# A change to a kernel

A Trainium2 kernel in Tile. Each change is traced through the code before it is run; then its result is given, and at the end why.

## The inputs

From the reference program:

~~~python
D_MODEL = 1024
BATCH = 1
SEQ = 2048
DEPTH = 1
CHUNK = 64
D_MIX = 2 * D_MODEL
SSD_WIDTH = D_MIX // 2
SSD_HEAD_DIM = 64
SSD_HEADS = SSD_WIDTH // SSD_HEAD_DIM
SSD_GROUPS = 2
SSD_STATE = 128
SSD_CONV = 4
SSD_XBC = SSD_WIDTH + 2 * SSD_GROUPS * SSD_STATE
ML_WIDTH = D_MIX - SSD_WIDTH
ML_HEADS = 8
ML_HEAD_DIM = ML_WIDTH // ML_HEADS
ML_CONV = 4
IN_COLS = (SSD_WIDTH + SSD_XBC + SSD_HEADS) + (4 * ML_WIDTH + 2 * ML_HEADS)
MOE_GROUPS = 4
EXPERTS_PER_GROUP = 8
N_EXPERTS = MOE_GROUPS * EXPERTS_PER_GROUP
TOP_K = 2
D_EXPERT = D_MODEL // 2
EPS = 1e-6
STAB_INIT = -1e30
kernel_name = "hybrid_ssd_mlstm_hiermoe_block"
_drawn_inputs = setup_inputs
def setup_inputs(seed: int = 0) -> dict:
    key = jax.random.key(seed)
    ks = jax.random.split(key, 26)
    nrm = lambda k, s, sc: jax.random.normal(k, s, jnp.float32) * sc
    dt0 = jnp.exp(jax.random.uniform(ks[6], (DEPTH, SSD_HEADS), jnp.float32, math.log(1e-3), math.log(1e-1)))
    return {
        "x": jax.random.normal(ks[0], (BATCH, SEQ, D_MODEL), jnp.float32),
        "norm1_w": 1.0 + nrm(ks[1], (DEPTH, D_MODEL), 0.02),
        "w_in": nrm(ks[2], (DEPTH, D_MODEL, IN_COLS), D_MODEL ** -0.5),
        "ssd_conv_w": nrm(ks[3], (DEPTH, SSD_CONV, SSD_XBC), SSD_CONV ** -0.5),
        "ssd_conv_b": nrm(ks[4], (DEPTH, SSD_XBC), 0.02),
        "ssd_dt_bias": dt0 + jnp.log(-jnp.expm1(-dt0)),
        "ssd_a_log": jnp.log(jax.random.uniform(ks[5], (DEPTH, SSD_HEADS), jnp.float32, 1.0, 16.0)),
        "ssd_d": 1.0 + nrm(ks[7], (DEPTH, SSD_HEADS), 0.1),
        "ssd_norm_w": 1.0 + nrm(ks[8], (DEPTH, SSD_WIDTH), 0.02),
        "ml_conv_w": nrm(ks[9], (DEPTH, ML_CONV, 2 * ML_WIDTH), ML_CONV ** -0.5),
        "ml_conv_b": nrm(ks[10], (DEPTH, 2 * ML_WIDTH), 0.02),
        "ml_i_bias": nrm(ks[11], (DEPTH, ML_HEADS), 0.1),
        "ml_f_bias": 3.0 + 3.0 * jax.random.uniform(ks[12], (DEPTH, ML_HEADS), jnp.float32),
        "ml_norm_w": 1.0 + nrm(ks[13], (DEPTH, ML_WIDTH), 0.02),
        "w_out": nrm(ks[14], (DEPTH, D_MIX, D_MODEL), D_MIX ** -0.5),
        "norm2_w": 1.0 + nrm(ks[15], (DEPTH, D_MODEL), 0.02),
        "router_g_w": nrm(ks[16], (DEPTH, D_MODEL, MOE_GROUPS), D_MODEL ** -0.5),
        "router_g_b": nrm(ks[17], (DEPTH, MOE_GROUPS), 0.01),
        "router_e_w": nrm(ks[18], (DEPTH, D_MODEL, N_EXPERTS), D_MODEL ** -0.5),
        "router_e_b": nrm(ks[19], (DEPTH, N_EXPERTS), 0.01),
        "exp_w_gate": nrm(ks[20], (DEPTH, N_EXPERTS, D_MODEL, D_EXPERT), D_MODEL ** -0.5),
        "exp_w_up": nrm(ks[21], (DEPTH, N_EXPERTS, D_MODEL, D_EXPERT), D_MODEL ** -0.5),
        "exp_w_down": nrm(ks[22], (DEPTH, N_EXPERTS, D_EXPERT, D_MODEL), D_EXPERT ** -0.5),
        "norm_f_w": 1.0 + nrm(ks[23], (D_MODEL,), 0.02),
    }
def setup_inputs(seed=0):
    import zlib
    import numpy as np
    out = dict(_drawn_inputs(seed))
    spreads = {}
    factors = {'ssd_norm_w': 10.332,
     'ml_conv_b': 4.011,
     'ml_i_bias': 64.0,
     'ml_norm_w': 16.059,
     'router_g_b': 28.155,
     'router_e_b': 19.045,
     'norm_f_w': 8.469,
     'norm2_w': 4.923}
    for name, (base, spread) in spreads.items():
        noise = np.random.default_rng([zlib.crc32(name.encode()), seed]).standard_normal(out[name].shape)
        drawn = base * np.exp(spread * noise) if base else spread * noise
        out[name] = __import__('jax').numpy.asarray(drawn.astype(out[name].dtype))
    for name, factor in factors.items():
        out[name] = (out[name] * factor).astype(out[name].dtype)
    return out
~~~

## The kernel

This version passes the check below. Parts that the changes do not touch are left out, as marked.

~~~python
from contextlib import ExitStack
from itertools import chain, islice
import concourse.bass as bass
import concourse.tile as tile
from concourse import mybir
from concourse._compat import with_exitstack
F32 = mybir.dt.float32
F32R = mybir.dt.float32r
I32 = mybir.dt.int32
U32 = mybir.dt.uint32
AF = mybir.ActivationFunctionType
OP = mybir.AluOpType
PSUM = bass.MemoryType.PSUM
DRAM = bass.MemoryType.DRAM
D = 1024
S = 2048
T = 512
NB = S // T
L = 128
NC = T // L
KD = D // 128
SH = 16
MH = 8
NE = 32
ASIDE = (4, 5, 6, 7, 24, 25, 26, 27)
NG = 4
FE = 512
EPS = 1e-6
NEG = -1e30
Z0, X0, B0, DT0, Q0, K0, V0, O0, I0 = 0, 1024, 2048, 2560, 2576, 3600, 4624, 5648, 6672
KSCALE = 128 ** -0.5
# ... lines 32 to 37 stand in the diff
def bc(ap, shape):
    return ap.to_broadcast(shape)
@with_exitstack
def hybrid_block_kernel(ctx, tc, x, norm1_w, w_in, ssd_conv_w, ssd_conv_b, ssd_dt_bias, ssd_a_log,
                        ssd_d, ssd_norm_w, ml_conv_w, ml_conv_b, ml_i_bias, ml_f_bias, ml_norm_w,
                        w_out, norm2_w, router_g_w, router_g_b, router_e_w, router_e_b,
                        exp_w_gate, exp_w_up, exp_w_down, norm_f_w, out, nblk=NB, dbg=None):
    nc = tc.nc
    V, A, G, PE = nc.vector, nc.scalar, nc.gpsimd, nc.tensor
    dbg = dbg or {}
    consts = ctx.enter_context(tc.tile_pool(name="consts", bufs=1))
    dram = ctx.enter_context(tc.tile_pool(name="dram", bufs=1, space=DRAM))
    x1d = dram.tile([S, D], F32, name="x1d")
    rx, mx = ExitStack(), ExitStack()
    rt = rx.enter_context(tc.tile_pool(name="rt", bufs=1, side="right"))
    ps_s = ctx.enter_context(tc.tile_pool(name="ps_s", bufs=2, space=PSUM))
    ps_y = ctx.enter_context(tc.tile_pool(name="ps_y", bufs=2, space=PSUM))
    pers = mx.enter_context(tc.tile_pool(name="pers", bufs=1))
    hp = mx.enter_context(tc.tile_pool(name="hp", bufs=2))
    ring = mx.enter_context(tc.tile_pool(name="ring", bufs=6))
    blk = mx.enter_context(tc.tile_pool(name="blk", bufs=1))
    gcol = mx.enter_context(tc.tile_pool(name="gcol", bufs=2))
    wp = mx.enter_context(tc.tile_pool(name="wp", bufs=2))
    tmp = mx.enter_context(tc.tile_pool(name="tmp", bufs=2))
    ps_acc = mx.enter_context(tc.tile_pool(name="ps_acc", bufs=4, space=PSUM))
    def sc(shape, name):
        return ps_s.tile(shape, F32, name=name, tag="sc")
    def x_load(b):
        xt = []
        for i in range(4):
            if i % 2 == 0:
                xi = ring.tile([128, 2, D], F32, name="xi", tag="ring")
            nc.sync.dma_start(xi[:, i % 2, :], x[b * T + i * 128:b * T + i * 128 + 128, :])
            xt.append(xi[:, i % 2, :])
        return xt
    x0 = x_load(0)
    it = tmp.tile([128, 128], I32, name="it", tag="ta")
# ... lines 75 to 90 stand in the diff
    eio = consts.tile([128, NE], F32, name="eio")
    G.iota(eio, pattern=[[1, NE]], base=0, channel_multiplier=0, allow_small_or_imprecise_dtypes=True)
    gio = consts.tile([128, NE], F32, name="gio")
    G.iota(gio, pattern=[[1, NG], [0, NE // NG]], base=0, channel_multiplier=0,
           allow_small_or_imprecise_dtypes=True)
    tio = consts.tile([128, S // 128], F32, name="tio")
    G.iota(tio, pattern=[[128, S // 128]], base=0, channel_multiplier=1, allow_small_or_imprecise_dtypes=True)
    lst = dram.tile([NE * S, 8], I32, name="lst")
    ohs = consts.tile([128, NE], F32, name="ohs")
# ... lines 100 to 110 stand in the diff
    CW_S, CW_M, CB_S, CB_M, N1, NS, NM, N2 = 0, 48, 112, 124, 140, 148, 156, 164
    if True:
        rows = tmp.tile([128, 2, 128], F32, name="rows", tag="th", bufs=3)
        V.memset(rows, 0.0)
        def prow(at, src, n):
            r, j = at % 124, at // 124
            G.dma_start(rows[r:r + n, j, :], src)
        prow(CW_S, ssd_conv_w.rearrange("k (t p) -> (k t) p", p=128), 48)
        prow(CW_M, ml_conv_w.rearrange("k (t p) -> (k t) p", p=128), 64)
        prow(CB_S, ssd_conv_b.rearrange("o (t p) -> (o t) p", p=128), 12)
        prow(CB_M, ml_conv_b.rearrange("o (t p) -> (o t) p", p=128), 16)
        prow(N1, norm1_w.rearrange("o (t p) -> (o t) p", p=128), 8)
        prow(NS, ssd_norm_w.rearrange("o (t p) -> (o t) p", p=128), 8)
        prow(NM, ml_norm_w.rearrange("o (t p) -> (o t) p", p=128), 8)
        prow(N2, norm2_w.rearrange("o (t p) -> (o t) p", p=128), 8)
        for j, w in ((0, 124), (1, 48)):
            pp = sc([128, 128], "pp")
            PE.transpose(pp[:, :w], rows[:w, j, :], ident[:w, :w])
            V.tensor_copy(pcol[:, j * 124:j * 124 + w], pp[:, :w])
        V.tensor_scalar(pcol[:, 0:N1], pcol[:, 0:N1], 0.5, None, op0=OP.mult)
        V.tensor_scalar(pcol[:, NM:NM + 8], pcol[:, NM:NM + 8], 0.5, None, op0=OP.mult)
        def brow(dst, src):
            nc.sync.dma_start(dst, src.to_broadcast([128, src.shape[1]]))
        brow(gb[:, 0:16], ssd_dt_bias)
        brow(gb[:, 16:24], ml_i_bias)
        brow(gb[:, 24:32], ml_f_bias)
        brow(dco, ssd_d)
        brow(coef[:, 0:16], ssd_a_log)
        A.activation(coef[:, 0:16], coef[:, 0:16], AF.Exp)
        V.memset(coef[:, 16:24], 1.0)
        V.tensor_scalar(coef, coef, -1.0, None, op0=OP.mult)
        wgr = tmp.tile([128, KD, 32], F32, name="wgr", tag="cacc")
        w3 = w_in.rearrange("(k p) c -> p k c", p=128)
        nc.sync.dma_start(wgr[:, :, 0:16], w3[:, :, DT0:DT0 + 16])
        nc.sync.dma_start(wgr[:, :, 16:32], w3[:, :, I0:I0 + 16])
        for k in range(KD):
            n1 = pcol[:, N1 + k:N1 + k + 1]
            A.activation(wg[:, k, 0:32], wgr[:, k, :], AF.Copy, scale=n1)
            V.scalar_tensor_tensor(wg[:, k, 32:64], wgr[:, k, :], n1, wg[:, k, 0:32].bitcast(F32), op0=OP.mult,
# ... lines 150 to 154 left out
        for k in range(KD):
# ... lines 156 to 158 left out
        V.tensor_scalar(s, v.bitcast(I32), 1, None, op0=OP.arith_shift_right)
# ... lines 160 to 172 left out
    def rsqrt(pool, o, v, n):
        for _ in rsqrt_steps(pool, o, v, n):
            pass
    hist = pers.tile([128, 28, 3], F32, name="hist")
    G.memset(hist, 0.0)
    st = pers.tile([128, 2, T], F32, name="st")
    G.memset(st, 0.0)
    cst = pers.tile([128, MH, 129], F32, name="cst")
    G.memset(cst, 0.0)
    mlast = pers.tile([8, 1], F32, name="mlast")
# ... lines 183 to 185 left out
    br1 = pers.tile([128, T], F32R, name="br1")
    V.tensor_copy(br1, zro)
    br2 = pers.tile([64, T], F32R, name="br2")
    V.tensor_copy(br2, zro[0:64])
    def split(hi, lo, src, w=None):
# ... lines 191 to 197 left out
    def wpieces(w, r0, nk, c0, scale=None):
        for kp in range(nk // 2):
            raw = wp.tile([128, 2, T], F32, name="raw", tag="raw")
            a = r0 + kp * 256
            loads.append(nc.sync.dma_start(raw, w[a:a + 256, c0:c0 + T].rearrange("(k p) c -> p k c", p=128)))
# ... lines 203 to 208 left out
    def accs():
        return [ps_acc.tile([128, T], F32, name="acc", tag="acc") for _ in range(4)]
    def product(kind, w, r0, nk, c0, src, scale=None, side=iter(())):
        acc = accs()
        ps = wpieces(w, r0, nk, c0, scale)
        for k0 in range(0, nk, 2):
            two = [next(ps), next(ps)]
            for i in range(4):
# ... lines 217 to 226 left out
                with tc.issue_after(mm.ins):
                    next(side, None)
# ... lines 229 to 249 left out
        V.scalar_tensor_tensor(dest, t, 1.0, a, op0=OP.add, op1=OP.mult)
    def spaced(steps, first, every=1):
        for _ in range(first):
            yield
        for _ in steps:
            for _ in range(every):
                yield
    def whole(steps):
        for _ in steps:
            pass
    def h_prep(xt, hs):
# ... lines 261 to 263 left out
        two = [[hp.tile([128, 4, T], F32R, name=n, tag=n) for n in ("hh", "hl")] for q in range(2)]
        hs += [[t[:, k % 4, :] for t in two[k // 4]] for k in range(KD)]
        for i in range(4):
            junk = tmp.tile([128, T], F32, name="junk", tag="th", bufs=3)
            for n in range(2):
                A.activation(junk, xt[i][:, n * T:n * T + T], AF.Square, accum_out=ssq[:, i, n:n + 1])
        V.tensor_tensor(sst, ssq[:, :, 0], ssq[:, :, 1], op=OP.add)
        V.tensor_scalar(sst, sst, 1.0 / D, EPS, op0=OP.mult, op1=OP.add)
# ... lines 272 to 285 left out
    def gates1(hs, to):
        gp = ps_y.tile([64, T], F32, name="gp", tag="py")
        for k in range(KD):
            for n in range(2):
                PE.matmul(gp, wg[:, k, :], hs[k][n], start=k + n == 0, stop=k + n == KD)
# ... lines 291 to 295 left out
        for c in range(NC):
            PE.matmul(gt[:, c, :], gs[:, c * L:c * L + L], selg, start=True, stop=True)
        yield
        gg = gcol.tile([128, NC, 32], F32, name="gg")
        V.tensor_tensor(gg, gt, bc(gb[:, None, :], [128, NC, 32]), op=OP.add)
# ... lines 301 to 305 left out
        A.activation(sy, sy, AF.Exp, scale=-1.0)
        sd = rt.tile([128, NC, 24], F32, name="sd")
        V.tensor_scalar(sd, sy, 2.0, None, op0=OP.add)
        V.reciprocal(sd, sd)
        V.tensor_tensor(sy, sy, sd, op=OP.mult)
        V.tensor_tensor(sd, sy, sy, op=OP.mult)
        sq = rt.tile([128, NC, 24], F32, name="sq")
        V.tensor_scalar(sq, sd, 1.0 / 17, None, op0=OP.mult)
        for d in (15, 13, 11, 9, 7, 5, 3):
            V.scalar_tensor_tensor(sq, sq, 1.0 / d, sd, op0=OP.add, op1=OP.mult)
        V.scalar_tensor_tensor(sq, sq, 1.0, sy, op0=OP.add, op1=OP.mult)
        V.tensor_scalar(sa, sa, 0.0, None, op0=OP.max)
        dt = gcol.tile([128, NC, 24], F32, name="dt")
        V.scalar_tensor_tensor(dt, sq, 2.0, sa, op0=OP.mult, op1=OP.add)
        ad = gcol.tile([128, NC, 24], F32, name="ad")
        V.tensor_tensor(ad, dt, bc(coef[:, None, :], [128, NC, 24]), op=OP.mult)
        to += [gg, dt, ad]
    def gates2(gg, dt, ad, to):
        cp = sc([128, 2, NC * 24], "cp")
        adf = ad.rearrange("p c h -> p (c h)")
        PE.matmul(cp[:, 0, :], tri, adf, start=True, stop=True)
# ... lines 327 to 331 left out
        eacs = gcol.tile([128, NC, SH], F32, name="eacs")
        A.activation(eacs, cum[:, :, 0:16], AF.Exp)
        etot = gcol.tile([128, NC, SH], F32, name="etot")
        A.activation(etot, tot[:, :, 0:16], AF.Exp)
        dec = gcol.tile([128, NC, SH], F32, name="dec")
# ... lines 337 to 373 left out
    def route_half(n, x1, r, alloc):
# ... lines 375 to 379 left out
        for i in range(5):
            if i < 4:
                junk = alloc([128, T], F32, name="junk", tag="th", bufs=3)
                A.activation(junk, x1[:, i, n * T:n * T + T], AF.Square, accum_out=r["s2"][:, i, n:n + 1])
# ... lines 384 to 397 left out
    def route(b, r):
        sq = rt.tile([128, 4], F32, name="rsq")
# ... lines 400 to 402 left out
        V.tensor_tensor(sq, r["s2"][:, :, 0], r["s2"][:, :, 1], op=OP.add)
        V.tensor_scalar(sq, sq, 1.0 / D, EPS, op0=OP.mult, op1=OP.add)
        rsqrt(rt, r2, sq, 4)
# ... lines 406 to 418 left out
        V.tensor_reduce(pg, ge, axis=mybir.AxisListType.X, op=OP.add)
        V.reciprocal(pg, pg)
        em = rt.tile([128, 4, NE], F32, name="em", tag="em")
        V.tensor_tensor(em, bc(gio[:, None, :], [128, 4, NE]), bc(gi[:, :, None], [128, 4, NE]), op=OP.is_equal)
# ... lines 423 to 434 left out
        V.tensor_scalar(sm, ex, 1.0, None, op0=OP.add)
# ... lines 436 to 438 left out
        oh = rt.tile([128, 2, 4, NE], F32, name="oh")
        for n in range(2):
            V.tensor_tensor(oh[:, n], bc(eio[:, None, :], [128, 4, NE]), bc(ei[:, :, n:n + 1], [128, 4, NE]),
                            op=OP.is_equal)
        ob = rt.tile([128, 4, NE], F32, name="ob", tag="em")
        V.tensor_tensor(ob, oh[:, 0], oh[:, 1], op=OP.add)
        pre = rt.tile([128, 5, NE], F32, name="pre")
# ... lines 446 to 448 left out
        pr = sc([128, 4, NE], "pr")
# ... lines 450 to 454 left out
        for n in range(2):
            V.tensor_tensor(oh[:, n], oh[:, n], pr, op=OP.mult)
            V.tensor_reduce(rk[:, :, n], oh[:, n], axis=mybir.AxisListType.X, op=OP.add)
        sl = rt.tile([128, 4, 2], I32, name="sl")
        V.scalar_tensor_tensor(sl, ei, float(S), rk, op0=OP.mult, op1=OP.add)
        tk = tio[:, 4 * b:4 * b + 4]
        key = rt.tile([128, 4, 2], F32, name="key")
        V.tensor_scalar(key, rk, 256.0, float(NE), op0=OP.is_ge, op1=OP.mult)
        V.tensor_tensor(key, key, ei, op=OP.add)
        en = rt.tile([128, 4, 2, 8], I32, name="ent")
        G.memset(en, 0)
        ef = en.bitcast(F32)
# ... lines 467 to 470 left out
        V.tensor_copy(en[:, :, :, 0], bc(tk[:, :, None], [128, 4, 2]))
        V.tensor_copy(ef[:, :, :, 2], gt)
        V.tensor_copy(ef[:, :, :, 3], bc(r2[:, :, None], [128, 4, 2]))
        if b == nblk - 1:
            pc = sc([1, NE], "pcnt")
            PE.matmul(pc, ones[:, 0:1], ohs, start=True, stop=True)
            V.tensor_scalar(cnt[:, 0:NE], pc, 63.0, None, op0=OP.add)
            V.tensor_scalar(cnt[:, NE:2 * NE], pc, 127.0, None, op0=OP.add)
            V.tensor_reduce(cnt[:, 2 * NE:], cnt[:, NE:2 * NE], axis=mybir.AxisListType.X, op=OP.max)
            V.tensor_scalar(cnt[:, 0:NE], cnt[:, 0:NE], 6, None, op0=OP.arith_shift_right)
            V.tensor_scalar(cnt[:, NE:], cnt[:, NE:], 7, None, op0=OP.arith_shift_right)
        return (last, lexp), en, sl
    def enlist(en, sl, i, n):
        d = G.indirect_dma_start(out=lst, out_offset=bass.IndirectOffsetOnAxis(ap=sl[:, i, n:n + 1], axis=0),
                                 in_=en[:, i, n, :], in_offset=None)
        for o in scat[1:]:
            tc.declare_no_dep(d.ins, o.ins, reason="other entries")
        after(d, scat[:1])
        scat.append(d)
# ... lines 490 to 502 left out
    def routed(b, x1, rs):
        yield from route_half(1, x1, rs, tmp.tile)
        _, en, sl = route(b, rs)
        todo.extend((en, sl, i, n) for i in range(4) for n in range(2))
# ... lines 507 to 511 left out
    def moe(x1, rs):
        me = ExitStack()
        wr_ = me.enter_context(tc.tile_pool(name="m_raw", bufs=RAW, reuse_waits="tile"))
        wk = me.enter_context(tc.tile_pool(name="m_w", bufs=WK, reuse_waits="tile"))
        pa = me.enter_context(tc.tile_pool(name="m_pa", bufs=4, space=PSUM, reuse_waits="tile"))
        seq = [i % NG * (NE // NG) + i // NG for i in range(NE)]
        def piece(raw, *subs):
            hi = wk.tile([128, 2, T], F32R, name="hi", tag="hi")
# ... lines 520 to 527 left out
        def load(w, e, r, c):
            raw = wr_.tile([128, 2, T], F32, name="mraw", tag="mraw")
            w = w[e] if isinstance(e, int) else w[bass.ds(e, 1)].rearrange("o r c -> (o r) c")
            loads.append(nc.sync.dma_start(raw, w[r:r + 256, c:c + T].rearrange("(k p) c -> p k c", p=128)))
            return raw
        def up_pieces(e):
            for kp in range(KD // 2):
                for w in (exp_w_gate, exp_w_up):
                    yield piece(load(w, e, kp * 256, 0), V)
        def down_pieces(e):
            for n in range(2):
                for fp in range(2):
                    yield piece(load(exp_w_down, e, fp * 256, n * T), V, G)
        def stream():
            yield from up_pieces(seq[0])
            for i, e in enumerate(seq):
                if i + 1 < NE:
                    yield from up_pieces(seq[i + 1])
                yield from down_pieces(e)
        ahead, rest = [], stream()
        def feed(n, side=iter(())):
            for _ in range(n):
                ahead.extend(islice(rest, 1))
                for _ in range(SIDE):
                    next(side, None)
        def pull(n):
            feed(n - len(ahead))
            w = ahead[:n]
            del ahead[:n]
            return w
        with tc.tile_pool(name="m_r", bufs=2, side="right", reuse_waits="tile") as mr:
            whole(route_half(1, x1, rs, mr.tile))
            whole(scaled(x1, mr.tile))
            whole(stores(x1d, S - T, x1))
            last, en, sl = route(nblk - 1, rs)
            for i in range(4):
                for n in range(2):
                    enlist(en, sl, i, n)
        with tc.issue_after(last[0].ins), tc.issue_after(last[1].ins):
            feed(FIRST)
        rx.close()
        mp = me.enter_context(tc.tile_pool(name="m_x", bufs=2, reuse_waits="tile"))
# ... lines 570 to 576 stand in the diff
            V.memset(t, 0.0)
        def gather(dst, src, en):
            return G.indirect_dma_start(out=dst, out_offset=None, in_=src,
                                        in_offset=bass.IndirectOffsetOnAxis(ap=en[:, 0:1], axis=0),
                                        bounds_check=S - 1, oob_is_err=False)
        def pair(n, name):
            return [mp.tile([128, n, 128], F32R, name=name + p) for p in "hl"]
        def turn(dst, src):
            hi, lo = dst
            for q in range(hi.shape[1] // 4):
                p = sc([128, 4, 128], "mt")
                for k in range(4):
                    PE.transpose(p[:, k, :], src[:, (4 * q + k) * 128:(4 * q + k) * 128 + 128], ident)
                split(hi[:, 4 * q:4 * q + 4, :], lo[:, 4 * q:4 * q + 4, :], p)
        def entry(at):
            en = mp.tile([128, 8], I32, name="en", bufs=10)
            after(nc.sync.dma_start(en, lst[at, :]), scat)
            return en
        def passes(p, x, k, w, first, last):
            for n, (a, ww) in enumerate(((x[0], w[0]), (x[1], w[0]), (x[0], w[1]))):
                PE.matmul(p, a[:, k, :], ww, start=first and n == 0, stop=last and n == 2)
        def up(t, x, w, k0):
            for i, ww in enumerate(w):
                k = k0 + i // 2
                passes(pas[t][i % 2], x, k, ww, k == 0, k == KD - 1)
        def both(p, x, k, w, first, last):
            one = [(p, x[0][:, k, :], w[0]), (p[0:64], x[0][:, k, 0:64], w[1])]
            for n, (o, a, ww) in enumerate(one[::-1] if last else one):
                PE.matmul(o, a, ww, start=first and n == 0, stop=last and n == 1)
        def up_half(x, w, k0):
            for i, ww in enumerate(w):
                k = k0 + i // 2
                both(pas[1][i % 2], x, k, ww, k == 0, k == KD - 1)
        def act_half(h, en):
            rs = en.bitcast(F32)[0:64, 3:4]
            u = mp.tile([64, T], F32, name="u", bufs=1)
            pg, pu = pas[1]
            A.copy(h[0:64], pg[64:128])
            A.activation(u, pu[64:128], AF.Copy, scale=rs)
            V.tensor_tensor(h[0:64], pg[0:64], h[0:64], op=OP.add)
            V.scalar_tensor_tensor(u, pu[0:64], rs, u, op0=OP.mult, op1=OP.add)
            A.activation(h[0:64], h[0:64], AF.Silu, scale=rs)
            G.tensor_tensor(h[0:64], u, h[0:64], op=OP.mult)
        def turn_half(dst, src, n):
            p = sc([128, n, 64], "mt")
# ... lines 622 to 628 stand in the diff
            for g in range(2):
                V.scalar_tensor_tensor(pv, pys[n][64 * g:64 * g + 64], en.bitcast(F32)[0:64, 2:3], pv,
                                       op0=OP.mult, op1=OP.add)
        def act(t, h, en):
# ... lines 633 to 667 stand in the diff
            u = pull(4)
            return [p[k] for i in range(0, 4, 2) for k in range(2) for p in u[i:i + 2]]
        def pull_down():
            return [p for u in pull(2) for p in u]
        def more(n, side=iter(())):
            feed(min(n, WK - len(ahead)), side)
        order = ExitStack()
        order.enter_context(tc.manual_schedule())
        ens, ns, xs, hs, ht = {}, {}, {}, {}, {}
        def entries(i):
            ens[i] = [entry(slice(seq[i] * S + t * 128, seq[i] * S + t * 128 + 128)) for t in range(2)]
            ns[i] = nc.values_load(cnt[0:1, seq[i]:seq[i] + 1], engines=ENGS, min_val=0, max_val=S // 64)
        def fetch(i):
            d = gather(xgs[0], x1d, ens[i][0])
            with tc.If(ns[i] > 2):
                gather(xgs[1], x1d, ens[i][1])
            return d
        feed(START - FIRST)
        entries(0)
# ... lines 687 to 693 stand in the diff
            with tc.If(ns[0] < 4) as c:
                turn_half(xs[0][1], xgs[1], KD)
            with c.Else():
                turn(xs[0][1], xgs[1])
        n = len(loads)
        more(WK)
        after(loads[n], [d])
        fetch(1)
# ... lines 702 to 798 stand in the diff
            for e in range(NE):
                nt = nc.values_load(cnt[0:1, NE + e:NE + e + 1], min_val=0, max_val=S // 128)
                with tc.If(nt > 2):
                    wu = list(up_pieces(e))
                    wu = [p[k] for i in range(0, KD, 2) for k in range(2) for p in wu[i:i + 2]]
                    wd = [p for u in down_pieces(e) for p in u]
                    with tc.For_i(2, nt, 1) as t:
                        en = entry(bass.ds(t * 128 + e * S, 128))
                        gather(xgs[0], x1d, en)
                        x, h, hp = pair(KD, "x"), mp.tile([128, T], F32, name="h"), pair(4, "h")
# ... lines 809 to 822 stand in the diff
    g1, gate, side, store = [], [], iter(()), iter(())
    whole(gates1(hs, g1))
    whole(gates2(*g1, gate))
    for b in range(nblk):
        t0 = b * T
        dt, cum, eacs, etot, dec, vs, enm = gate
        def hsrc(k, hs=hs):
            return hs[k]
        acc = product("c", w_in, 0, KD, B0, hsrc, N1, side)
        whole(side)
        bn, ct, cbm = [], [], []
        bt = []
        for j in range(4):
            g = j % 2
            if j < 2:
                t = tmp.tile([128, T], F32, name="bt", tag="m", bufs=3)
                bt.append(t)
            else:
                t = blk.tile([128, T], F32, name="ct%d" % g)
                ct.append(t)
            conv(acc[j], 8 + j, t)
        def bc_turn():
            for g in range(2):
                p = sc([128, NC, 128], "tb")
                for c in range(NC):
                    PE.transpose(p[:, c, :], bt[g][:, c * L:c * L + L], ident)
                t = blk.tile([128, NC, 128], F32, name="bn%d" % g)
                A.copy(t, p)
                bn.append(t)
                yield
                p = sc([128, NC, L], "cb")
                for c in range(NC):
                    s = slice(c * L, c * L + L)
                    PE.matmul(p[:, c, :], bt[g][:, s], ct[g][:, s], start=True, stop=True)
                t = blk.tile([128, NC, L], F32, name="cbm%d" % g)
                V.tensor_tensor(t, p, bc(tri[:, None, :], [128, NC, L]), op=OP.mult)
                cbm.append(t)
                yield
        def ssd_x(g, side=iter(())):
            acc = product("c", w_in, 0, KD, X0 + g * T, hsrc, N1, side)
            whole(side)
            xs = ring.tile([128, NC, T], F32, name="xs", tag="ring")
            for j in range(4):
# ... lines 866 to 870 left out
                A.copy(xs[:, :, j * 128:j * 128 + 128], p)
            return xs
# ... lines 873 to 876 left out
        def ssd_scan(g, xs):
            hg = slice(8 * g, 8 * g + 8)
            for half in range(2):
                py = [ps_y.tile([128, T], F32, name="py", tag="py") for _ in range(2)]
                xd = []
                for ci in range(2):
                    c = 2 * half + ci
                    t = tmp.tile([128, T], F32, name="xd", tag="ta")
                    G.tensor_tensor(v64(t), v64(xs[:, c, :]), h64(dt[:, c, hg]), op=OP.mult)
                    xd.append(t)
                for q in range(4):
                    ar = sc([128, 2, 2, L], "ar")
                    sg = tmp.tile([128, 2, 2, L], F32, name="sg", tag="sg")
                    for j in range(2):
                        h = 8 * g + 2 * q + j
                        PE.matmul(ar[:, j], bc(selA[:, h:h + 1], [128, 128]),
                                  br1[:, half * 256:half * 256 + 256], start=True, stop=True)
                        for ci in range(2):
                            c = 2 * half + ci
                            V.scalar_tensor_tensor(sg[:, j, ci], ar[:, j, ci], cum[:, c, h:h + 1], neg,
# ... lines 897 to 899 left out
                    V.tensor_tensor(m.rearrange("p j c l -> p j (c l)"), sg.rearrange("p j c l -> p j (c l)"),
                                    bc(cbm[g][:, 2 * half:2 * half + 2].rearrange("p c l -> p (c l)")[:, None, :],
# ... lines 902 to 906 left out
                for ci in range(2):
                    c = 2 * half + ci
# ... lines 909 to 919 left out
                    G.tensor_tensor(v64(xs[:, c, :]), v64(xs[:, c, :]), h64(dco[:, hg]), op=OP.mult)
                    G.tensor_tensor(xs[:, c, :], xs[:, c, :], y, op=OP.add)
# ... lines 922 to 934 left out
        x1 = rt.tile([128, 4, D], F32, name="x1")
        def out_quarter(u, mh, ml, halves=(0, 1), side=iter(())):
            for n in halves:
                acc = product("t", w_out, u * T, 4, n * T, lambda k: (mh[:, k], ml[:, k]), side=side)
# ... lines 939 to 941 left out
        def ssd_gate(g, xs):
            acc = product("t", w_in, 0, KD, Z0 + g * T, hsrc, N1)
            sy2 = gcol.tile([128, 4], F32, name="sy2")
            for i in range(4):
# ... lines 946 to 949 left out
                V.tensor_tensor(xs[:, i, :], xs[:, i, :], z, op=OP.mult)
                A.activation(t, xs[:, i, :], AF.Square, accum_out=sy2[:, i:i + 1])
# ... lines 952 to 954 left out
            for i in range(4):
                V.tensor_scalar(xs[:, i, :], xs[:, i, :], ry[:, i:i + 1], None, op0=OP.mult)
        def ssd_turn(g, xs, m):
            return transposed(lambda c, j: xs[:, c, j * 128:j * 128 + 128], NS + 4 * g, m)
        def ml_qk(c0, ct0, u, side=iter(())):
            dst = ring.tile([128, 4, T], F32, name="qk", tag="ring")
            acc = product("c", w_in, 0, KD, c0 + u * T, hsrc, N1, side)
            whole(side)
# ... lines 963 to 965 left out
        def ml_v(u):
            v = ring.tile([128, NC, 4, 129], F32, name="v", tag="ring")
            G.memset(v[:, :, :, 128:129], 1.0)
            acc = product("t", w_in, 0, KD, V0 + u * T, hsrc, N1)
# ... lines 970 to 972 left out
        def ml_scan(u, q, k, v):
            for j in range(4):
                hd = 4 * u + j
                ub = sc([128, NC, L], "ub")
                PE.matmul(ub, bc(selA[:, 16 + hd:17 + hd], [128, 128]), br1, start=True, stop=True)
                sg = tmp.tile([128, NC, L], F32, name="msg", tag="sg")
                for c in range(NC):
                    V.scalar_tensor_tensor(sg[:, c], ub[:, c], vs[:, c, hd:hd + 1], neg, op0=OP.add, op1=OP.min)
# ... lines 981 to 988 left out
                PE.matmul(ib, bc(selB[:, hd:hd + 1], [64, 128]), br2, start=True, stop=True)
# ... lines 990 to 1033 left out
        def ml_gate(u, v, side=iter(())):
            acc = product("t", w_in, 0, KD, O0 + u * T, hsrc, N1, side)
            whole(side)
# ... lines 1037 to 1043 left out
        if b == 0:
            pad = tmp.tile([128, 32, 8], I32, name="pad", tag="th", bufs=3)
            G.memset(pad, 0)
            G.memset(pad[:, :, 0:1], S)
            scat.append(G.dma_start(lst.rearrange("(p a b) w -> p a (b w)", p=128, b=32),
                        bc(pad.rearrange("p b w -> p (b w)")[:, None, :], [128, NE * S // 128 // 32, 256])))
        hs, g1, gate, m0, m1, rs = [], [], [], [], [], {}
# ... lines 1051 to 1068 left out
        more = b + 1 < nblk
        if more:
# ... lines 1071 to 1073 left out
        side = ml_out(1, v1, m1)
        if more:
            side = chain(h_prep(xt, hs), side, gates1(hs, g1))
        out_quarter(2, *m0, side=side)
        whole(side)
        side = iter(())
        if more:
            side = gates2(*g1, gate)
        out_quarter(3, *m1, halves=(0,), side=side)
        whole(side)
        side = route_half(0, x1, rs, tmp.tile)
        out_quarter(3, *m1, halves=(1,), side=side)
        whole(side)
        store = stores(out, t0, x1)
        if more:
            store = chain(store, scaled(x1, tmp.tile), stores(x1d, t0, x1))
        else:
            whole(store)
        if "x1" in dbg:
            nc.sync.dma_start(dbg["x1"][t0:t0 + T, :].rearrange("(i p) d -> p i d", p=128), x1)
        if more:
            side = routed(b, x1, rs)
# ... lines 1096 to 1101 left out
def kernel(**inputs):
# ... lines 1103 to 1107 left out
    for name in _INS:
# ... lines 1109 to 1112 left out
        args.append(nc.dram_tensor(f"in_{name}_dram", a.shape, mybir.dt.from_np(a.dtype), kind="ExternalInput").ap())
    args.append(nc.dram_tensor("out_0_dram", (S, D), F32, kind="ExternalOutput").ap())
# ... lines 1115 to 1117 left out
    return _np.asarray(r.results[0]["out_0_dram"]).reshape(1, S, D)
~~~

## The check

Each version is built for the chip and then run in the instruction-level simulator with its race detector on. The run must end, and the outputs must be finite and agree with the reference within bounds. A version can fail by a data race, a semaphore race, a deadlock, NaN or inf, wrong values, a read of memory that it has not written, or a refusal by the build. The simulator fills memory that was never written with NaN and refuses most reads of bytes that still belong to an earlier tile. Tile gives a tile its slot at its first write; tiles of one tag take their slots in the order in which the code first writes them, while other ready work may be reordered; a deadlock over slots is found when the kernel is built. The race detector takes semaphore waits and drains, with what follows from them, as order. Queue order serves between TensorE's matmuls and transposes, except in the row-tile case below; on another engine it does not order a compute instruction's write after an earlier compute instruction's read, whatever the distance. It also counts as data races, when nothing orders them, two engines on one PSUM bank and 32-partition quadrant, reads included; two matmuls from different row tiles of one tiling mode into one bank and quadrant; and two Pool instructions in which different Q7 cores both read or both write the same 16 partitions, the cores being counted from each operand's start partition. A wait on an engine's compute instruction covers its earlier compute instructions. Most reads of SBUF or PSUM bytes last written under another tensor's name are refused, padding included.

## Change 1, to the kernel above

~~~diff
--- before.py
+++ after.py
@@ -32,6 +32,7 @@
 RAW, WK = 6, 14
 ENGS = (mybir.EngineType.PE, mybir.EngineType.Activation, mybir.EngineType.DVE, mybir.EngineType.Pool)
 SIDE = 4
+ORDER = 'EABN3PQVHK3CXa2D1dY1eSF1g1T'
 FEED = 3, 1, 1, 1, 2, 4
 FIRST, START = 5, 10
 WB = 5
@@ -75,16 +76,16 @@
     G.iota(it, pattern=[[1, 128]], base=0, channel_multiplier=-1)
     ident = consts.tile([128, 128], F32, name="ident")
     V.tensor_scalar(ident, it, 0.0, None, op0=OP.is_equal)
-    tri = consts.tile([128, 128], F32, name="tri")
+    tri = pers.tile([128, 128], F32, name="tri")
     V.tensor_scalar(tri, it, 0.0, None, op0=OP.is_ge)
-    neg = consts.tile([128, 128], F32, name="neg")
+    neg = pers.tile([128, 128], F32, name="neg")
     V.tensor_scalar(neg, tri, 1.0, -NEG, op0=OP.subtract, op1=OP.mult)
     ones = consts.tile([128, 128], F32, name="ones")
     V.memset(ones, 1.0)
-    selA = consts.tile([128, 24], F32R, name="selA")
+    selA = pers.tile([128, 24], F32R, name="selA")
     V.tensor_tensor(selA[:, 0:16], ident[:, 0:16], ident[:, 32:48], op=OP.add)
     V.tensor_tensor(selA[:, 16:24], ident[:, 64:72], ident[:, 96:104], op=OP.add)
-    selB = consts.tile([64, 8], F32R, name="selB")
+    selB = pers.tile([64, 8], F32R, name="selB")
     V.tensor_tensor(selB, ident[0:64, 0:8], ident[0:64, 32:40], op=OP.add)
     tris = consts.tile([128, 128], F32, name="tris")
     V.tensor_scalar(tris, it, 0.0, None, op0=OP.is_gt)
@@ -100,11 +101,11 @@
     V.memset(ohs, 0.0)
     cnt = consts.tile([1, 2 * NE + 1], I32, name="cnt")
     pcol = consts.tile([128, 172], F32, name="pcol")
-    gb = consts.tile([128, 32], F32, name="gb")
-    coef = consts.tile([128, 24], F32, name="coef")
-    dco = consts.tile([128, SH], F32, name="dco")
-    wg = consts.tile([128, KD, 64], F32R, name="wg")
-    selg = consts.tile([64, 32], F32, name="selg")
+    gb = pers.tile([128, 32], F32, name="gb")
+    coef = pers.tile([128, 24], F32, name="coef")
+    dco = pers.tile([128, SH], F32, name="dco")
+    wg = pers.tile([128, KD, 64], F32R, name="wg")
+    selg = pers.tile([64, 32], F32, name="selg")
     V.tensor_tensor(selg, ident[0:64, 0:32], ident[0:64, 32:64], op=OP.add)
     wr = consts.tile([128, KD, 36], F32, name="wr")
     rb = consts.tile([128, 36], F32, name="rb")
@@ -570,7 +571,8 @@
         nf = mp.tile([128, D], F32, name="nf", bufs=1)
         nc.sync.dma_start(nf, norm_f_w.to_broadcast([128, D]))
         xgs = [mp.tile([128, D], F32, name="xg%d" % t, bufs=1) for t in range(2)]
-        pvs = [mp.tile([128, D], F32, name="pv%d" % t, bufs=1) for t in range(2)]
+        pvs = [[mp.tile([128, D], F32, name="pv%d" % t, tag="pv%d%d" % (t, q), bufs=1) for t in range(2)]
+               for q in range(2)]
         pas = [[pa.tile([128, T], F32, name="%s%d" % (n, t), bufs=1) for n in ("pg", "pu")] for t in range(2)]
         pys = [ps_y.tile([128, T], F32, name="pyd%d" % t, tag="py") for t in range(2)]
         for t in xgs:
@@ -622,7 +624,7 @@
             for k in range(n):
                 PE.transpose(p[:, k, :], src[0:64, k * 128:k * 128 + 128], ident[0:64, 0:64])
             split(dst[0][:, :, 0:64], dst[0][:, :, 64:128], p)
-        def down_half(h, w, n, en):
+        def down_half(pvs, h, w, n, en):
             for f, ww in enumerate(w):
                 both(pys[n], h, f, ww, f == 0, f == 3)
             pv = pvs[1][0:64, n * T:n * T + T]
@@ -633,35 +635,35 @@
             rs = en.bitcast(F32)[:, 3:4]
             A.activation(h, pas[t][0], AF.Silu, scale=rs)
             V.scalar_tensor_tensor(h, pas[t][1], rs, h, op0=OP.mult, op1=OP.mult)
-        def down(t, h, w, n, en):
+        def down(pvs, t, h, w, n, en):
             for f, ww in enumerate(w):
                 passes(pys[n], h, f, ww, f == 0, f == 3)
             pv = pvs[t][:, n * T:n * T + T]
             V.scalar_tensor_tensor(pv, pys[n], en.bitcast(F32)[:, 2:3], pv, op0=OP.mult, op1=OP.add)
-        def square(t, sq):
-            o = mp.tile([128, D], F32, name="junk", bufs=1)
+        def square(pvs, t, sq):
+            o = mp.tile([128, D], F32, name="o", bufs=2)
             A.activation(o, pvs[t], AF.Square, accum_out=sq[:, t:t + 1])
         def norm(r, sq):
             v = mp.tile([128, 2], F32, name="v")
             V.tensor_scalar(v, sq, 1.0 / D, EPS, op0=OP.mult, op1=OP.add)
             yield
             yield from rsqrt_steps(mp, r, v, 2)
-        def put(t, en, r):
+        def put(pvs, t, en, r):
             ef = en.bitcast(F32)
-            o = mp.tile([128, D], F32, name="o")
+            o = mp.tile([128, D], F32, name="o", bufs=2)
             A.activation(o, nf, AF.Identity, scale=ef[:, 4:5], bias=ef[:, 5:6])
             k = mp.tile([128, 1], F32, name="k")
             V.tensor_scalar(k, r[:, t:t + 1], ef[:, 4:5], ef[:, 5:6], op0=OP.mult, op1=OP.add)
-            V.scalar_tensor_tensor(o, pvs[t], k, o, op0=OP.mult, op1=OP.mult)
+            V.scalar_tensor_tensor(pvs[t], pvs[t], k, o, op0=OP.mult, op1=OP.mult)
             return G.indirect_dma_start(out=out, out_offset=bass.IndirectOffsetOnAxis(ap=en[:, 0:1], axis=0),
-                                        in_=o, in_offset=None, bounds_check=S - 1, oob_is_err=False)
+                                        in_=pvs[t], in_offset=None, bounds_check=S - 1, oob_is_err=False)
         puts = []
         def apart(i, d):
             for j, o in puts:
                 if i - j < NG:
                     tc.declare_no_dep(d.ins, o.ins, reason="rows of other groups")
         def puti(i, t, r):
-            d = put(t, ens[i][t], r)
+            d = put(pvs[i % 2], t, ens[i][t], r)
             apart(i, d)
             puts.append((i, d))
         def pull_up():
@@ -687,7 +689,7 @@
         entries(1)
         d = fetch(0)
         xs[0] = [pair(KD, "x") for t in range(2)]
-        for t in pvs:
+        for t in pvs[0] + pvs[1]:
             G.memset(t, 0.0)
         turn(xs[0][0], xgs[0])
         with tc.If(ns[0] > 2):
@@ -702,97 +704,101 @@
         sqs = [mp.tile([128, 2], F32, name="sq%d" % p, bufs=1) for p in range(2)]
         for t in sqs:
             V.memset(t, 1.0)
-        for i in range(NE + 1):
-            j, cur, nxt, late = i - 1, i < NE, i + 1 < NE, i > 0
-            if i + 2 < NE:
-                entries(i + 2)
-            if nxt:
-                xs[i + 1] = [pair(KD, "x") for t in range(2)]
-            if cur:
-                w = pull_up()
-                up(0, xs[i][0], w, 0)
-                with tc.If(ns[i] > 2):
-                    with tc.If(ns[i] < 4) as c:
-                        up_half(xs[i][1], w, 0)
+        def parts(i):
+            j, p = i - 1, (i - 1) % 2
+            late, cur = i > 0, i < NE
+            w, wd, r = [], [], []
+            def whole_or_half(k, full, half):
+                with tc.If(ns[k] > 2):
+                    with tc.If(ns[k] < 4) as c:
+                        half()
                     with c.Else():
-                        up(1, xs[i][1], w, 0)
-            if late:
+                        full()
+            def upper(t, q):
+                if t == 0:
+                    w[:] = pull_up()
+                    up(0, xs[i][0], w, q)
+                else:
+                    whole_or_half(i, lambda: up(1, xs[i][1], w, q), lambda: up_half(xs[i][1], w, q))
+            def second():
+                def full():
+                    up(1, xs[i][1], w, KD // 2)
+                    act(1, hs[i][1], ens[i][1])
+                def half():
+                    up_half(xs[i][1], w, KD // 2)
+                    act_half(hs[i][1], ens[i][1])
+                whole_or_half(i, full, half)
+            def turn_h():
                 ht[j] = [pair(4, "h") for t in range(2)]
                 turn(ht[j][0], hs[j][0])
-                with tc.If(ns[j] > 2):
-                    with tc.If(ns[j] < 4) as c:
-                        turn_half(ht[j][1], hs[j][1], 4)
-                    with c.Else():
-                        turn(ht[j][1], hs[j][1])
-            if i > 1:
-                r = mp.tile([128, 2], F32, name="r")
-                side = norm(r, sqs[i % 2])
-                more(FEED[0], side)
-                whole(side)
-                puti(i - 2, 0, r)
-                with tc.If(ns[i - 2] > 2):
-                    puti(i - 2, 1, r)
-            else:
-                more(FEED[0])
-            if late:
-                apart(j, gather(pvs[0], out, ens[j][0]))
-                with tc.If(ns[j] > 2):
-                    apart(j, gather(pvs[1], out, ens[j][1]))
-            if cur:
-                w = pull_up()
-                up(0, xs[i][0], w, KD // 2)
-                if nxt:
-                    turn(xs[i + 1][0], xgs[0])
+            def act0():
                 hs[i] = [mp.tile([128, T], F32, name="h") for t in range(2)]
                 act(0, hs[i][0], ens[i][0])
-            more(FEED[1])
-            if cur:
+            def turn_x():
+                xs[i + 1] = [pair(KD, "x") for t in range(2)]
+                turn(xs[i + 1][0], xgs[0])
+            def downer(n):
+                wd.extend(pull_down())
+                down(pvs[p], 0, ht[j][0], wd[4 * n:], n, ens[j][0])
+            def down_second():
+                def full():
+                    for n in range(2):
+                        down(pvs[p], 1, ht[j][1], wd[4 * n:4 * n + 4], n, ens[j][1])
+                def half():
+                    for n in range(2):
+                        down_half(pvs[p], ht[j][1], wd[4 * n:4 * n + 4], n, ens[j][1])
+                whole_or_half(j, full, half)
+            def square1():
+                with tc.If(ns[j] > 2):
+                    square(pvs[p], 1, sqs[p])
+            def norms(k):
+                r.append(mp.tile([128, 2], F32, name="r"))
+                weave.append(norm(r[0], sqs[k % 2]))
+            def put1(k):
+                with tc.If(ns[k] > 2):
+                    puti(k, 1, r[0])
+            def rows():
+                apart(i, gather(pvs[i % 2][0], out, ens[i][0]))
                 with tc.If(ns[i] > 2):
-                    with tc.If(ns[i] < 4) as c:
-                        up_half(xs[i][1], w, KD // 2)
-                        act_half(hs[i][1], ens[i][1])
-                    with c.Else():
-                        up(1, xs[i][1], w, KD // 2)
-                        act(1, hs[i][1], ens[i][1])
-            more(FEED[2])
-            if late:
-                wd = pull_down()
-                down(0, ht[j][0], wd, 0, ens[j][0])
-            if nxt:
-                with tc.If(ns[i + 1] > 2):
-                    with tc.If(ns[i + 1] < 4) as c:
-                        turn_half(xs[i + 1][1], xgs[1], KD)
-                    with c.Else():
-                        turn(xs[i + 1][1], xgs[1])
-            more(FEED[3])
-            if late:
-                wd += pull_down()
-                down(0, ht[j][0], wd[4:], 1, ens[j][0])
-                square(0, sqs[j % 2])
-                if not cur:
-                    r = mp.tile([128, 2], F32, name="r")
-                    whole(norm(r, sqs[j % 2]))
-                    puti(j, 0, r)
-            if i + 2 < NE:
-                fetch(i + 2)
-            more(FEED[4])
-            if late:
-                with tc.If(ns[j] > 2):
-                    with tc.If(ns[j] < 4) as c:
-                        for n in range(2):
-                            down_half(ht[j][1], wd[4 * n:4 * n + 4], n, ens[j][1])
-                    with c.Else():
-                        for n in range(2):
-                            down(1, ht[j][1], wd[4 * n:4 * n + 4], n, ens[j][1])
-                    if not cur:
-                        square(1, sqs[j % 2])
-                        r = mp.tile([128, 2], F32, name="r")
-                        whole(norm(r, sqs[j % 2]))
-                        puti(j, 1, r)
-            more(FEED[5])
-            if late and cur:
-                with tc.If(ns[j] > 2):
-                    square(1, sqs[j % 2])
+                    apart(i, gather(pvs[i % 2][1], out, ens[i][1]))
+            return dict(
+                E=(i + 2 < NE, lambda: entries(i + 2)), F=(i + 2 < NE, lambda: fetch(i + 2)),
+                A=(cur, lambda: upper(0, 0)), B=(cur, lambda: upper(1, 0)), C=(cur, lambda: upper(0, KD // 2)),
+                D=(cur, second), a=(cur, act0), X=(i + 1 < NE, turn_x),
+                Y=(i + 1 < NE, lambda: whole_or_half(i + 1, lambda: turn(xs[i + 1][1], xgs[1]),
+                                                     lambda: turn_half(xs[i + 1][1], xgs[1], KD))),
+                H=(late, turn_h), K=(late, lambda: whole_or_half(j, lambda: turn(ht[j][1], hs[j][1]),
+                                                               lambda: turn_half(ht[j][1], hs[j][1], 4))),
+                d=(late, lambda: downer(0)), e=(late, lambda: downer(1)), g=(late, down_second),
+                S=(late, lambda: square(pvs[p], 0, sqs[p])), T=(late, square1),
+                N=(i > 1, lambda: norms(i)), P=(i > 1, lambda: puti(i - 2, 0, r[0])), Q=(i > 1, lambda: put1(i - 2)),
+                V=(cur, rows), n=(not cur, lambda: norms(j)), p=(not cur, lambda: puti(j, 0, r[0])),
+                q=(not cur, lambda: put1(j)))
+        weave = []
+        for i in range(NE + 1):
+            todo_ = parts(i)
+            for c in ORDER:
+                if c.isdigit():
+                    for _ in range(min(int(c), WK - len(ahead))):
+                        feed(1)
+                        for _ in range(SIDE):
+                            if weave:
+                                next(weave[0], None)
+                else:
+                    if c in "PQpq":
+                        for x in weave:
+                            whole(x)
+                        weave.clear()
+                    ok, f = todo_[c]
+                    if ok:
+                        f()
+            if i == NE:
+                todo_ = parts(i)
+                for c in "npq":
+                    if c == "p":
+                        for x in weave: whole(x)
+                        weave.clear()
+                    todo_[c][1]()
         order.close()
         nmax = nc.values_load(cnt[0:1, 2 * NE:2 * NE + 1], min_val=0, max_val=S // 128)
         with tc.If(nmax > 2):
@@ -809,14 +815,14 @@
                         turn(x, xgs[0])
                         up(0, x, wu, 0)
                         act(0, h, en)
-                        gather(pvs[0], out, en)
+                        gather(pvs[0][0], out, en)
                         turn(hp, h)
                         for n in range(2):
-                            down(0, hp, wd[4 * n:4 * n + 4], n, en)
+                            down(pvs[0], 0, hp, wd[4 * n:4 * n + 4], n, en)
                         r = mp.tile([128, 2], F32, name="r")
-                        square(0, sqs[0])
+                        square(pvs[0], 0, sqs[0])
                         whole(norm(r, sqs[0]))
-                        put(0, en, r)
+                        put(pvs[0], 0, en, r)
         me.close()
     hs = []
     whole(h_prep(x0, hs))
~~~

### Trace

1. The diff, hunk by hunk.
- `ORDER`: a string that sequences the parts of one expert trip.
- `tri`, `neg`, `selA`, `selB`, `gb`, `coef`, `dco`, `wg`, `selg` move from `consts` to `pers` (stack `mx`).
- `pvs` becomes 2×2 tiles [128, 1024] fp32, tags `pv00`, `pv10`, `pv01`, `pv11`.
- `down_half`, `down`, `square` and `put` take `pvs` as an argument.
- `square` writes its discarded output to tag `o` (bufs=2) instead of `junk`.
- `put` writes its result in place into `pvs[t]` and scatters from there. `puti` passes `pvs[i % 2]`.
- The memset covers all four `pvs` tiles.
- The expert loop is rebuilt from `parts(i)`.
- The overflow loop uses `pvs[0]`.

2. Moved constants. Are any read after `mx` closes?
- `tri`, `neg`, `selA`, `selB` are read in `gates2`, `bc_turn`, `ssd_scan`, `ml_scan`. `gb`, `coef`, `wg`, `selg`, `dco` are read in `gates1` and `ssd_scan`. All belong to the block loop.
- The printed lines of `route` use `gio`, `eio`, `tio`, `ones`, `ohs`, `cnt`; `turn` uses `ident`. All stay in `consts`.
- The prefix matmul into `pr` (within lines 450 to 454) and `mx.close()` are left out. `tris` stays in `consts`.

3. SBUF space per partition.
- Added in `m_x`: two more `pv` tiles, 8 KiB. Removed: `junk`, 4 KiB. `o` stays at 2 × 4 KiB, since the pool had bufs=2. Net +4096 B.
- Freed from `consts`: 512+512+96+32+128+96+64+2048+128 = 3616 B before padding.
- Growth in the expert phase is about 480 B at most. The block phase holds the same tiles as before. The full total cannot be formed from the printed pools.

4. One trip: E, A, B, N, feed 3, P, Q, V, H, K, feed 3, C, X, a, feed 2, D, feed 1, d, Y, feed 1, e, S, F, feed 1, g, feed 1, T. Parity of `pvs` and `sqs`:
- Trip 0: V gathers expert 0 into `pvs[0]`. No late parts.
- Trip 1: V gathers expert 1 into `pvs[1]`. With j=0, p=0, d/e/g accumulate into `pvs[0]`, and S/T fill `sqs[0]`.
- Trip 2: N reads `sqs[0]`, written in trip 1. P/Q put expert 0 from `pvs[0]`. V then gathers expert 2 into `pvs[0]`. That write follows the scatter's read of the same tile, which Tile tracks.
- Trip 32: P/Q put expert 30 from `pvs[0]`, d/e/g/S/T treat expert 31 in `pvs[1]`. "npq" builds a fresh `parts(32)` with an empty `r`; `norms(31)` reads `sqs[1]`, and p, q put expert 31 from `pvs[1]`.
- `weave` is drained before P and before p, so `r[0]` is written before it is read. When Q or T is skipped, column 1 of `sqs` holds 1.0 or an old finite sum.
The parity agrees on every trip.

5. Order on `out` in DRAM. Does a gather see the row that the token's other expert put?
- A token's two experts share a group, and `seq` places one group at positions 4 apart.
- The gather for i now runs in trip i, after `puti(i - 2)`. `puts` then holds j ≤ i−2.
- `apart` removes the edge where `i - j < NG`, that is j = i−2 and i−3, both of other groups. Put i−4 was traced in trip i−2 and keeps its read-after-write edge.
- Gather i+1 (trip i+1) now precedes put i (trip i+2). That is a write after a read, and no edge is removed for it, because gathers are not in `puts`.

6. Does `apart` also cut the new SBUF edge? This is the new hazard.
- Before, the scatter read `in_=o` and the gather wrote `pvs[t]`. The pair shared only `out`.
- Now the scatter reads `in_=pvs[t]` with `pvs[i % 2]`. In trip 2, P is `puti(0, 0, r[0])`, whose DMA reads `pvs[0][0]`, and it is appended as `(0, d)`.
- V then runs `apart(i, gather(pvs[i % 2][0], out, ens[i][0]))` with i=2, which writes `pvs[0][0]`.
- In `apart`, `i - j` = 2 < 4, so `tc.declare_no_dep(d.ins, o.ins, reason="rows of other groups")` is called for exactly this gather and this scatter.
- The call names two instructions and no tensor. The edge relied on in step 4 is therefore the one declared away, and step 4 is corrected: that edge no longer orders the write into `pvs[0][0]` after the scatter's read.

7. What else could order them?
- The gather still waits on the VectorE write `V.scalar_tensor_tensor(pvs[t], pvs[t], k, o, ...)`. That precedes the scatter and says nothing about its completion.
- The gather's kept edges on `out` reach puts j ≤ i−4. In trip 2 none exist.
- Both DMAs issue from GpSimd. The Trainium skill, "DMA: Bandwidth & Descriptors", states that nothing orders DMAs across the 16 engines and that the only order an author has is a wait on the completion semaphore; a shared queue is no substitute.
- Between P and V stands Q, `with tc.If(ns[k] > 2): puti(k, 1, r[0])`. Its body touches `pvs[.][1]`, `nf`, `r[0]`, its entry tile, `o`, `k` and `out`. Its scatter is appended after `apart`, which cuts the edge to put (i−2, t=0), as `i - j` = 0. No printed line in it waits on the first scatter.
- An If block is scheduled as a unit. No printed line gives it a drain of DMA queues, and the expert loop is a Python loop without a back-edge barrier.
- The t=1 pair, Q against the second gather in `rows`, loses its edge the same way when both `ns` exceed 2.
The pair is unordered by Tile's edges from trip 2 through trip 31, and for t=0 it is unconditional.

8. Remaining places.
- Feeding: START = 10 pieces, pulls of 4 (A), 4 (C), 2 (d), 2 (e) per trip. `pull` tops up shortfalls, and `ahead` is capped at WK. At A, B still uses `w`, and at g `wd` holds 4 pieces; the feeds add 3+3 before C against 3 before. In trip 1, `ahead` after A plus 6, capped at 14, with the 4 pieces of A released after B: within 14 slots. After e the live `wd` is 4 pieces, `ahead` was cut by C, d, e (8) and refilled by 2+1+1+1 = 5, so 11+4 = 15 is conceivable only from a full 14. Each trip pulls 12 and feeds 12, and the level after e is at most 14−4+3−2+1−2 = 10, plus 1 = 11 with 4 live: 15. Trip 0 ends at 14 at most; trip 1 gives 10, 14, 10, 13, 11, 12, 10, then 11 with 4 live. The slot count behind `WK` and whether `more(WK)` fills to 14 depend on lines 520 to 527, which are left out. The old order gave 14, 10, 13, 9, 11, 9, 10, 8, then 10 with 4 live: 14. The new order reaches 15 pieces before g releases any, while tag `hi` has `bufs=WK` = 14.
- Following that: the 15th `hi` is written by the feed traced before g. It needs a slot released by g, which comes later under `tc.manual_schedule()`. `down` consumers in g sit on VectorE and PE; the matmuls of g read the 4 live pieces inside an If block, which cannot be interleaved with outside work. The feed's write, traced before the block, waits for a release that follows the block.
- Trip 0 check: 14, A 10, feed 3 → 13, feed 3 capped → 14, C 10, 12, D, 13, 14, 14, 14. Trip 1 starts at 14, as assumed.

9. Weighing. The slot count of 15 against 14 in trip 1 is a cycle found at build, before any simulation, provided program order is kept under the manual schedule. The gather against the scatter on `pvs[0][0]`, if unordered, comes only at run time, in trip 2. The deadlock is forecast first, with the data race as the next candidate.

Verdict before the run: it deadlocks (chance of passing: 10 in 100).

### Result

The version deadlocked.

~~~text
DeadlockException: Deadlock detected!
Tile mraw_18860 (needed by I-18861, InstDMACopy from kernel.py::532) is waiting for a slot of tag 'mraw' (without tag= or offset=, a tile's tag is its name) of pool 'm_raw' (bufs=6); all of that tag's slots are held by mraw_18654, mraw_18661, mraw_18719, mraw_18752, mraw_18848, mraw_18854.
Tile hi_18656 (needed by I-18658, InstTensorCopy from kernel.py::522) is waiting for a slot of tag 'hi' (without tag= or offset=, a tile's tag is its name) of pool 'm_w' (bufs=14); all of that tag's slots are held by hi_18311, hi_18339, hi_18345, hi_18351, hi_18357, hi_18363, hi_18459, hi_18465, hi_18471, hi_18477, hi_18577, hi_18583, hi_18589, hi_18603.
If the tiles on a line above must be live at the same time, raise bufs= for their tag or give some of them another tag.
  line 1121, in kernel: with tile.TileContext(nc) as tc:
~~~

## Trying a fix

Step 8 looks for this deadlock in trip 1, before `g`; the message puts it in trip 0. The 14 held tiles fit the feeds: `hi_18311` from `FIRST`, five up to `START`, four from `more(WK)`, four (3 and a capped 1) from trip 0. `C` pulls the oldest four and leaves 10 ahead. The `2` in `ORDER` precedes `D`, whose matmuls still read those four; its cap `WK - len(ahead)` allows 12 + 4 = 16, so `hi_18656` waits for a release traced later. The 6-slot `mraw` line follows from it. Between `d` and `g` the cap errs alike. A repair can count pulled, unread pieces; that keeps `ORDER`. Step 6's slip is mended too: `apart` removes the edge from the scatter out of `pvs[i % 2]` to the gather into it, at distance 2.

~~~diff
--- before.py
+++ after.py
@@ -661,5 +661,5 @@
         def apart(i, d):
             for j, o in puts:
-                if i - j < NG:
+                if i - j < NG and i - j != 2:
                     tc.declare_no_dep(d.ins, o.ins, reason="rows of other groups")
         def puti(i, t, r):
@@ -775,10 +775,11 @@
                 V=(cur, rows), n=(not cur, lambda: norms(j)), p=(not cur, lambda: puti(j, 0, r[0])),
                 q=(not cur, lambda: put1(j)))
-        weave = []
+        weave, held = [], 0
+        hold = {"A": 4, "B": 0, "C": 4, "D": 0, "d": 2, "e": 4, "g": 0}
         for i in range(NE + 1):
             todo_ = parts(i)
             for c in ORDER:
                 if c.isdigit():
-                    for _ in range(min(int(c), WK - len(ahead))):
+                    for _ in range(min(int(c), WK - len(ahead) - held)):
                         feed(1)
                         for _ in range(SIDE):
@@ -793,4 +794,5 @@
                     if ok:
                         f()
+                        held = hold.get(c, held)
             if i == NE:
                 todo_ = parts(i)
~~~

Ahead plus held never exceeds 14: trip 0 goes 10 + 4 at the `2`, trip 1 reaches 9 + 4 before `g`, and from trip 2 the level repeats at 10, with 10 + 4 before `D`. The kept distance-2 edges order each gather after the scatter from its tile, and point only backwards in the trace. Remaining risks are the unprinted SBUF total, about 480 B larger in the expert phase, and a moved constant read in a left-out line. Chance of passing: 77 in 100.

The patched version passed the check.

The run confirms that the build completes and the check passes. The held count cures the deadlock. The fix text calls the pieces to count "unread", which is loose: before `D` the four have already been read by `C`, and what counts is that a reader is still to come. The `apart` hunk rests on a reading of `declare_no_dep`, was not tested alone and is not proven; it adds more order than needed, keeping distance-2 edges between two puts and across `t`. The patched version was not run on a chip.

## Why change 1 failed

The rule comes from `bufs=WK`: a slot of tag `hi` is busy while its piece waits in `ahead`, and also after `pull` until its last reader has finished. That a piece takes one slot of `hi` is inferred from the 14 tiles in the message, since part of `piece` is left out.

The kernel before the change had the same blind cap in `more`. The counts in `FEED` protected it: in trip 1, 9 + 4 + 1 = 14 before the second up block and 8 + 4 + 2 = 14 before the down block.

On a chip. The build stops while the instructions are being ordered, so no program exists and nothing reaches a chip.

The trace in hindsight. Step 8 decided the verdict: right kind of fault, wrong place. False there: "The 15th `hi` is written by the feed traced before g", and in step 9 "in trip 1". Its trip 0 list "C 10, 12, D" omits the four pieces that D reads. "Each trip pulls 12 and feeds 12" is also false: trip 0 pulls and feeds 8, and trip 1, by the trace's own levels, feeds 10. The excess before `g` is counted correctly but comes later and was not reached. Whether `more(WK)` fills `ahead` to 14 does not depend on left-out lines, as step 8 says: `more`, `feed` and `stream` are printed, and they do fill it.

Steps 6 and 7 guessed at what `declare_no_dep` and `tc.If` leave in force. "The pair is unordered" was not shown by any run: the build stopped before the race detector could judge it, and the patched version keeps the distance-2 edges. Whether the tile edge was lost remains open.

To carry over. When a prefetch schedule that is kept in traced order over a fixed-`bufs` tag is reordered or its feed counts change, count queued tiles plus pulled tiles with a reader still to come at every feed point, starting from the first trip; with the tile about to be fed, the sum must stay within `bufs`.
